# A change to a kernel

A Trainium2 kernel in Tile. Each change is traced through the code before it is run; then its result is given, and at the end why.

## The inputs

From the reference program:

~~~python
D_MODEL = 1024
BATCH = 1
SEQ = 256
DEPTH = 2
N_HEADS_A = 8
HEAD_DIM_A = 64
D_A = N_HEADS_A * HEAD_DIM_A
ATTN_PATTERNS = ((128, 1), (512, 4), (2048, 16))
ATTN_BLOCK = 128
NUM_BUCKETS = 32
MAX_DISTANCE = 2048
N_HEADS_M = 4
HEAD_DIM_M = 128
D_M = N_HEADS_M * HEAD_DIM_M
CONV_K = 4
MLSTM_CHUNK = 128
P_IN = 3 * D_A + 2 * D_M
D_FF = 2816
N_EXPERTS = 8
TOP_K = 2
D_FF_E = 3584
N_DENSE = (DEPTH + 1) // 2
N_MOE = DEPTH // 2
ALPHA = (2.0 * DEPTH) ** 0.25
BETA = (8.0 * DEPTH) ** -0.25
LN_EPS = 1e-5
CONV_CH = D_MODEL // 4
CONV_WIDTH = 31
MOBA_HEADS = 4
MOBA_HEAD_DIM = D_MODEL // 16
MOBA_WIDTH = MOBA_HEADS * MOBA_HEAD_DIM
MOBA_BLOCK = 256
MOBA_TOPK = 3
MOBA_Q_CHUNK = 64
GLA_HEADS = 4
GLA_WIDTH = D_MODEL // 2
GLA_DV = GLA_WIDTH // GLA_HEADS
GLA_DK = GLA_DV // 2
GLA_GATE_RANK = 16
GLA_TAU = 16.0
GLA_CHUNK = 32
MIX_WIDTH = CONV_CH + MOBA_WIDTH + GLA_WIDTH
FFN_CONV_WIDTH = 3
NORM_EPS = 1e-6
NEG_INF = -1e30
COL_A = 2 * CONV_CH
COL_B = 3 * MOBA_WIDTH
def setup_inputs(seed=0):
    out = dict(first_inputs(seed))
    for name, value in second_inputs(seed + 1).items():
        if name != "x":
            out[name + "_2"] = value
    return out
def setup_inputs(seed=0):
    import zlib
    import numpy as np
    out = dict(_drawn_inputs(seed))
    spreads = {}
    factors = {'b_gate': 8.0,
     'conv_b': 2.947,
     'm_norm_g': 6.485,
     'router_b': 7.921,
     'conv_b_2': 2.705,
     'conv_ln_b_2': 6.216,
     'gla_gate_b_2': 2.734,
     'ffn_conv_b_2': 3.057}
    for name, (base, spread) in spreads.items():
        noise = np.random.default_rng([zlib.crc32(name.encode()), seed]).standard_normal(out[name].shape)
        drawn = base * np.exp(spread * noise) if base else spread * noise
        out[name] = __import__('jax').numpy.asarray(drawn.astype(out[name].dtype))
    for name, factor in factors.items():
        out[name] = (out[name] * factor).astype(out[name].dtype)
    return out
~~~

## The kernel

This version passes the check below. Parts that the changes do not touch are left out, as marked.

~~~python
import math
from contextlib import ExitStack, nullcontext
from itertools import islice
import numpy as np
import concourse.bass as bass
import concourse.tile as tile
from concourse import mybir
F32 = mybir.dt.float32
F32R = mybir.dt.float32r
I32 = mybir.dt.int32
U32 = mybir.dt.uint32
AF = mybir.ActivationFunctionType
OP = mybir.AluOpType
AX = mybir.AxisListType
P = 128
D = 1024
KD = D // P
T = 256
TB = T // P
DEPTH = 2
D_A = 512
H_A, HD_A = 8, 64
H_M, HD_M = 4, 128
N_BUCKETS, MAX_DIST = 32, 2048
PATTERNS = ((128, 1), (512, 4), (2048, 16))
D_FF = 2816
N_E, D_E = 8, 3584
SLOTS = 128
ALPHA = (2.0 * DEPTH) ** 0.25
LN_EPS = 1e-5
NORM_EPS = 1e-6
CONV_W = 31
CHUNK = 32
BIG = 1e30
WCOLS = 2048
FIRST_CUTS = [(0, 3), (3, 3), (6, 2)]
RAW, HL = 5, 3
SLOT = 3
LATER = 5
SHIFT = 8
OFFSETS = (40, 8, 16, 24)
SOON, FIRST, LAST = 70, 200, -200
class Pair:
    def __init__(self, hi, lo):
        self.parts = hi, lo
    def tokens(self, b, k):
        return tuple(t[:, b, k] for t in self.parts)
    def row(self, k):
        return tuple(t[:, :, k] for t in self.parts)
    def blocks(self, k0, n, b=slice(None)):
        return tuple(t[:, b, k0:k0 + n] for t in self.parts)
class Weights:
    def __init__(self, name, lead, r0, c0, shape):
        self.name, self.lead, self.r0, self.c0, self.shape = name, lead, r0, c0, shape
    def __getitem__(self, s):
        r, c = s if isinstance(s, tuple) else (s, slice(None))
        r0, r1, _ = r.indices(self.shape[0])
        c0, c1, _ = c.indices(self.shape[1])
        return Weights(self.name, self.lead, self.r0 + r0, self.c0 + c0, (r1 - r0, c1 - c0))
class Store:
    NAMES = ("w_in", "w_gate", "w_br_a", "w_br_m", "w_o", "ffn_w13", "ffn_w2", "exp_w13", "exp_w2",
             "w_in_2", "w_out_2", "ffn_w_up_2", "ffn_w_down_2")
    def __init__(self, nc, data):
        self.data, self.blocks, self.used = data, {}, 0
        self.size = sum(data[n].size for n in self.NAMES)
        self.ap = nc.dram_tensor("in_weights_dram", (self.size,), F32, kind="ExternalInput").ap()
    def matrix(self, name, *lead):
        return Weights(name, lead, 0, 0, self.data[name].shape[len(lead):])
    def block(self, w):
        key = w.name, w.lead, w.r0, w.c0, w.shape
        if key not in self.blocks:
            self.blocks[key] = self.used
            self.used += w.shape[0] * w.shape[1]
        n = w.shape[0] * w.shape[1] // P
        return bass.AP(tensor=self.ap.tensor, offset=self.ap.offset + self.blocks[key], ap=[[n, P], [1, n]])
    def array(self):
        out = np.empty(self.size, np.float32)
        for (name, lead, r0, c0, (r, c)), at in self.blocks.items():
            part = self.data[name][lead][r0:r0 + r, c0:c0 + c]
            out[at:at + r * c] = part.reshape(r // P, P, c).transpose(1, 0, 2).reshape(-1)
        assert self.used == self.size
        return out
class Net:
    def __init__(self, ctx, tc, a):
        self.tc, self.nc, self.a, self.ctx = tc, tc.nc, a, ctx
        nc = self.nc
        pool = lambda name, **k: ctx.enter_context(tc.tile_pool(name=name, **k))
# ... lines 88 to 92 left out
        self.pt = pool("tp", bufs=4, space=bass.MemoryType.PSUM)
        self.places, self.hold = [], []
        self.att = 3
        self.xs = self.xp.tile([P, 2, TB, KD, P], F32R, name="xs")
        self.xT = Pair(self.xs[:, 0], self.xs[:, 1])
        self.X = self.xp.tile([P, TB, D], F32, name="X")
        x = a["x"].rearrange("o (b p) d -> p (o b) d", p=P)
        self.ident = self.cp.tile([P, P], F32, name="ident")
        with tc.high_priority(1000):
            nc.sync.dma_start(self.ident, a["c_ident"])
            for b in range(TB):
# ... lines 104 to 106 left out
        self.nhalf = self.cp.tile([P, 8], F32, name="nhalf")
        nc.vector.memset(self.nhalf, -0.5)
        self.ones = self.cp.tile([P, P], F32, name="ones")
        nc.vector.memset(self.ones, 1.0)
    def mm(self):
        return self.pm.tile([P, 512], F32, name="mm")
    def tp(self):
        return self.pt.tile([P, 512], F32, name="tp")
    def split(self, hi, lo, src, after=None):
        act = self.nc.scalar.copy(hi, src)
        with self.tc.issue_after(after.ins) if after else nullcontext():
            dve = self.nc.vector.tensor_sub(lo, src, hi.bitcast(F32))
        self.last_split = act, dve
        return dve
    def behind(self):
        stack = ExitStack()
        for i in (*self.last_split, self.last_mm):
            stack.enter_context(self.tc.issue_after(i.ins))
        return stack
    def load(self, src, kb, n):
        place = self.places.pop(0) if self.places else None
        raw = place() if place else self.wp.tile([P, WCOLS], F32, name="raw", bufs=RAW)
        with self.tc.high_priority(SOON):
            self.last_load = self.nc.sync.dma_start(raw[:, :kb * n], self.a["weights"].block(src))
        return raw
    def weights(self, src, kb, n):
        raw = self.load(src, kb, n)
        with self.tc.high_priority(SOON):
            hi = self.wp.tile([P, WCOLS + SHIFT], F32R, name="whi")
            lo = self.wp.tile([P, WCOLS + SHIFT], F32R, name="wlo")
            self.split(hi[:, :kb * n], lo[:, :kb * n], raw[:, :kb * n], self.hold.pop(0) if self.hold else None)
        self.last_weights = self.last_split
        def part(k, s=slice(0, n)):
            return tuple(t[:, k * n + s.start:k * n + s.stop] for t in (hi, lo))
        return part
    def scratch(self):
        t = self.wp.tile([P, WCOLS], F32, name="scratch", tag="raw", bufs=RAW)
        return t.rearrange("p (b d) -> p b d", b=TB)
    def mul3(self, out, lhs, rhs, start, stop):
        mm = self.nc.tensor.matmul
        mm(out, lhs[0], rhs[0], start=start, stop=False)
        mm(out, lhs[0], rhs[1], start=False, stop=False)
        self.last_mm = mm(out, lhs[1], rhs[0], start=False, stop=stop)
    def gemm_t(self, w, xT, done, n=256):
        K, N = w.shape
        kb = K // P
        for c in range(0, N, n):
            part = self.weights(w[:, c:c + n], kb, n)
            for f in range(0, n // P, 2):
                bank = self.mm().rearrange("p (f t) -> p f t", t=T)
                for j in range(2):
                    s = slice((f + j) * P, (f + j + 1) * P)
                    for k in range(kb):
                        self.mul3(bank[:, j].rearrange("p (b t) -> p b t", b=TB), part(k, s), xT.row(k),
                                  k == 0, k == kb - 1)
                done(c // P + f, bank)
    def gemm(self, w, xT, kb=4, n=512, cuts=None, tail=2):
        K, N = w.shape
        nn = N // n
        ps = [[self.mm()[:, :n] for _ in range(nn)] for _ in range(TB)]
        cuts = cuts or [(k, kb) for k in range(0, K // P, kb)]
        groups = [[c] for c in cuts[:-tail]] + [cuts[-tail:]]
        first, last = cuts[0][0], sum(cuts[-1]) - 1
        for group in groups:
            work = []
            for k0, m in group:
                part = self.weights(w[k0 * P:(k0 + m) * P, :], m, N)
                work += [(k0 + k, k, part) for k in range(m)]
            for b in range(TB):
                todo = [(j, *w) for j in range(nn) for w in work] if group is groups[-1] else \
                    [(j, *w) for w in work for j in range(nn)]
                for j, kk, k, part in todo:
# ... lines 179 to 181 left out
    def gemm_pair(self, wa, wg, xT):
        ws = [self.weights(w, KD, 256) for w in (wa, wg)]
        banks = []
        for b in range(TB):
            bank = self.mm()
            for j, part in enumerate(ws):
                for k in range(KD):
                    self.mul3(bank[:, j * 256:(j + 1) * 256], xT.tokens(b, k), part(k), k == 0, k == KD - 1)
            banks.append(bank)
        return banks
    def act(self, *args, **kw):
        i = self.nc.scalar.activation(*args, **kw)
        self.last_act = i
        return i
    def new_pair(self, pool, name, n, tags=None):
        tags = tags or (name + "h", name + "l")
        return Pair(*(pool.tile([P, TB, n, P], F32R, name=name + c, tag=g) for c, g in zip("hl", tags)))
    def store(self, pair, k0, src):
        self.split(*pair.blocks(k0, src.shape[1]), src.rearrange("p k (b t) -> p b k t", b=TB))
    def transposed(self, xT, k0, b, src, n=4):
        bank = self.tp()
        for j in range(n):
            self.nc.tensor.transpose(bank[:, j * P:(j + 1) * P], src[:, j * P:(j + 1) * P], self.ident)
        self.split(*xT.blocks(k0, n, b), bank[:, :n * P].rearrange("p (j t) -> p j t", t=P))
    def rsqrt(self, out, var, eps, more=None):
        n = var.shape[1]
        v = self.sp.tile([P, 8], F32, name="rs_in")
        if more is None:
            self.nc.vector.tensor_scalar(v[:, :n], var, eps, None, op0=OP.add)
        else:
            self.nc.vector.tensor_scalar(v[:, :n], var, eps, more, op0=OP.add, op1=OP.add)
        self.last_pow = self.nc.gpsimd.tensor_tensor(out, v[:, :n], self.nhalf[:, :n], op=OP.pow)
    def row_bcast(self, pool, name, src, n, tag=None):
        t = pool.tile([P, n], F32, name=name, tag=tag or name)
        self.nc.gpsimd.dma_start(t, bass.AP(tensor=src.tensor, offset=src.offset, ap=[[0, P], [1, n]]))
        return t
    def rows_into(self, dst, src, queue=None):
        (queue or self.nc.gpsimd).dma_start(dst, bass.AP(tensor=src.tensor, offset=src.offset, ap=[[0, P], [1, dst.shape[1]]]))
    def columns(self, pool, name, rows):
        out, steps = self.column_steps(pool, name, rows)
        for load, turn in steps:
            turn(load())
        return out
    def column_steps(self, pool, name, rows):
        n = sum(r.shape[0] for r in rows)
        out = pool.tile([P, n], F32, name=name)
# ... lines 228 to 230 left out
        for c0 in range(0, n, P):
            part = flat[c0:c0 + P]
            m = len(part)
            def load(part=part, m=m):
                raw = self.sp.tile([P, P], F32, name="rows")
                i = 0
                while i < m:
                    r, r0 = part[i]
                    j = i
                    while j < m and part[j][0] is r:
                        j += 1
                    self.nc.gpsimd.dma_start(raw[i:j], r[r0:r0 + j - i])
                    i = j
                return raw
            def turn(raw, c0=c0, m=m):
                bank = self.tp()
                self.nc.tensor.transpose(bank[:, :m], raw[:m], self.ident[:m, :m])
                self.nc.vector.tensor_copy(out[:, c0:c0 + m], bank[:, :m])
            steps.append((load, turn))
        return out, steps
    def first_xT(self):
        xT = self.xT
        for b in range(TB):
            for k in range(0, KD, 4):
                self.transposed(xT, k, b, self.X[:, b, k * P:(k + 4) * P])
        return xT
    def moments(self, b, mv=None):
        nc, X = self.nc, self.X
        st = self.sp.tile([P, 2, 6], F32, name="ln_st")
        for j in range(2):
            nc.vector.bn_stats(st[:, j], X[:, b, j * 512:(j + 1) * 512])
        if mv is None:
            mv = self.sp.tile([P, 2], F32, name="ln_mv")
        nc.vector.bn_aggr(mv, st)
        return mv
    def layer_norm(self, G, B, b, xT=None, mv=None):
        nc, X = self.nc, self.X
        if mv is None:
            mv = self.moments(b)
        rs = self.sp.tile([P, 1], F32, name="ln_rs")
        self.rsqrt(rs, mv[:, 1:2], LN_EPS)
        for j in range(2):
            s = slice(j * 512, (j + 1) * 512)
            nc.vector.scalar_tensor_tensor(X[:, b, s], X[:, b, s], mv[:, 0:1], G[:, s], op0=OP.subtract, op1=OP.mult)
            nc.vector.scalar_tensor_tensor(X[:, b, s], X[:, b, s], rs, B[:, s], op0=OP.mult, op1=OP.add)
            if xT is not None:
                self.transposed(xT, 4 * j, b, X[:, b, s])
    def rms(self, G, b, out, xT=None, store=None):
        nc, X = self.nc, self.X
        ss = self.sp.tile([P, 2], F32, name="rms_ss")
        for j in range(2):
            s = slice(j * 512, (j + 1) * 512)
            nc.scalar.activation(out[:, s], X[:, b, s], AF.Square, scale=1.0 / math.sqrt(D), accum_out=ss[:, j:j + 1])
        rs = self.sp.tile([P, 1], F32, name="rms_rs")
        self.rsqrt(rs, ss[:, 0:1], NORM_EPS, ss[:, 1:2])
        for j in range(2):
            s = slice(j * 512, (j + 1) * 512)
            nc.vector.scalar_tensor_tensor(out[:, s], X[:, b, s], rs, G[:, s], op0=OP.mult, op1=OP.mult)
            if xT is not None:
                self.transposed(xT, 4 * j, b, out[:, s])
            if store is not None:
                nc.sync.dma_start(store[:, s], out[:, s])
    def residual(self, ps, b, alpha):
        for j in range(2):
            s = slice(j * 512, (j + 1) * 512)
            if alpha == 1.0:
                self.nc.vector.tensor_add(self.X[:, b, s], self.X[:, b, s], ps[b][j])
            else:
                self.nc.vector.scalar_tensor_tensor(self.X[:, b, s], self.X[:, b, s], alpha, ps[b][j],
                                                    op0=OP.mult, op1=OP.add)
    def bias_rows(self, pool):
        nc, a = self.nc, self.a
        rb = pool.tile([N_BUCKETS + 1, H_A], F32, name="rb")
        nc.vector.memset(rb, 1.0)
        nc.gpsimd.dma_start(rb[:N_BUCKETS], a["rel_bias"])
        hot = pool.tile([N_BUCKETS + 1, 384], F32, name="hot", tag="att_p", bufs=self.att)
        nc.gpsimd.dma_start(hot, a["c_bucket"])
        J = pool.tile([P, P], F32, name="J", tag="att_pT", bufs=self.att)
        nc.gpsimd.dma_start(J, a["c_flip"])
        def rest():
            bank = self.tp()
            nc.tensor.matmul(bank[:H_A, :384], rb, hot, start=True, stop=True)
            row = pool.tile([H_A, 384], F32, name="row", tag="att_p", bufs=self.att)
            nc.vector.tensor_scalar(row, bank[:H_A, :384], -1.0, None, op0=OP.mult)
            dr = self.dram.tile([H_A, 384], F32, name="rowd")
            nc.gpsimd.dma_start(dr, row)
            hank = [pool.tile([P, 4, T], F32, name="hank", tag=g) for g in ("yah", "yal")]
            for i, t in enumerate(hank):
                nc.gpsimd.dma_start(t, bass.AP(tensor=dr.tensor, offset=dr.offset + i * 4 * 384,
                                               ap=[[1, P], [384, 4], [1, T]]))
            return J, hank
        return rest
    def bias_table(self, J, hank):
        nc = self.nc
        for h in range(0, H_A, 2):
            bank = self.tp()
            nc.tensor.matmul(bank, J, hank[h // 4][:, h % 4:h % 4 + 2].rearrange("p h k -> p (h k)"), start=True, stop=True)
            nc.scalar.copy(self.Tb[:, h:h + 2].rearrange("p h k -> p (h k)"), bank)
    def softmax_pair(self, pool, qT, kT, blk, biases):
        nc = self.nc
        S = [self.tp() for _ in range(2)]
# ... lines 332 to 336 left out
        for i in range(2):
            p = pool.tile([P, 384], F32, name="att_p", bufs=self.att)
            nc.vector.tensor_add(p[:, 0:128], S[i][:, 0:128], biases[i][:, 128:256])
            nc.vector.tensor_add(p[:, 128:384], S[i][:, 128:384], biases[i])
            mn = pool.tile([P, 2], F32, name="att_mn", bufs=4)
# ... lines 342 to 345 left out
    def exp_head(self, p, mn, den):
        nc = self.nc
        nc.scalar.activation(p[:, 0:128], p[:, 0:128], AF.Exp, bias=mn[:, 0:1], scale=-1.0, accum_out=den[:, 0:1])
        self.last_exp = nc.scalar.activation(p[:, 128:384], p[:, 128:384], AF.Exp, bias=mn[:, 1:2], scale=-1.0,
                                             accum_out=den[:, 1:2])
    def transpose_p(self, pool, p):
        nc = self.nc
        bank = self.tp()
        for j in range(3):
            nc.tensor.transpose(bank[:, j * P:(j + 1) * P], p[:, j * P:(j + 1) * P], self.ident)
        pT = pool.tile([P, 3, P], F32, name="att_pT", bufs=self.att)
        nc.scalar.copy(pT.rearrange("p j q -> p (j q)"), bank[:, :384])
        return pT
    def dilated(self, pool, qT, kT, v, yT):
        nc = self.nc
        Y = None
        for blk in range(H_A // 2):
            heads = self.softmax_pair(pool, qT, kT, blk, [self.Tb[:, 2 * blk + i] for i in range(2)])
            pTs = []
            for p, mn in heads:
                den = pool.tile([P, 2], F32, name="att_den", bufs=4)
# ... lines 367 to 372 left out
            if blk % 2 == 0:
                Y = self.tp().rearrange("p (b t) -> p b t", t=T)
# ... lines 375 to 381 left out
    def mlstm_conv(self, pool, prm, xm):
        nc = self.nc
        cw = lambda j, h: prm[:, 16 + j * 4 + h:17 + j * 4 + h]
        xc = pool.tile([P, H_M, T], F32, name="t4a")
# ... lines 386 to 391 left out
        sg = pool.tile([P, H_M * T], F32, name="sg", tag="t4b")
# ... lines 393 to 397 left out
    def mlstm(self, pool, par, xm, xc, zg):
# ... lines 399 to 401 left out
        A, B = self.rank2
        qk = pool.tile([P, 2, H_M, T], F32, name="mqk")
        vT = pool.tile([P, H_M, T], F32, name="vT", tag="t4b")
# ... lines 405 to 412 left out
        v1 = pool.tile([P, TB, H_M, HD_M + 1], F32, name="v1")
# ... lines 414 to 423 left out
        kt = pool.tile([P, H_M, P], F32, name="kw")
# ... lines 425 to 429 left out
        R = pool.tile([4, 4, T], F32, name="rows4")
# ... lines 431 to 441 left out
        m1 = pool.tile([4, 1], F32, name="m1")
# ... lines 443 to 448 left out
        iw = pool.tile([4, P], F32, name="iw")
# ... lines 450 to 453 left out
        emn = pool.tile([P, TB, 4], F32, name="emn")
        nc.vector.tensor_copy(emn.rearrange("p b h -> p (b h)"), ep[:, :8])
        Dx = pool.tile([P, TB, H_M, P], F32, name="t4c")
# ... lines 457 to 466 left out
        qs = pool.tile([P, H_M, P], F32, name="qs")
# ... lines 468 to 470 left out
        C = pool.tile([P, H_M, HD_M + 1], F32, name="Cst")
# ... lines 472 to 476 left out
        st = pool.tile([P, TB, H_M, P], F32, name="t4a")
# ... lines 478 to 484 left out
        ym = pool.tile([P, TB, H_M, HD_M], F32, name="ym", tag="t4c")
        yT = self.new_pair(pool, "ym", 4, ("xm", "t4b"))
        for b in range(TB):
            banks = []
            den = pool.tile([P, H_M], F32, name="m_den", bufs=2)
            mv = pool.tile([P, H_M, 2], F32, name="m_mv", bufs=2)
            for h in range(0, H_M, 2):
# ... lines 492 to 499 left out
                for j in range(2):
                    s6 = pool.tile([P, 6], F32, name="m_s6", bufs=4)
# ... lines 502 to 505 left out
            var = pool.tile([P, H_M], F32, name="m_var", bufs=2)
            nc.vector.tensor_mul(var, mv[:, :, 1], den)
            nc.vector.tensor_mul(var, var, den)
            rs = pool.tile([P, H_M], F32, name="m_rs", bufs=2)
# ... lines 510 to 518 left out
    def mixer_params(self, l):
        nc, a, pool = self.nc, self.a, self.b1p
        rows = lambda t: t.rearrange("(r c) -> r c", c=P)
        prm, ((load, turn),) = self.column_steps(pool, "prm", [rows(a["b_gate"][l]),
                                                               a["conv_w"][l].rearrange("j (b c) -> (j b) c", c=P),
                                                               rows(a["conv_b"][l])])
        par = {"prm": prm}
        raw = load()
        wm = par["wm"] = pool.tile([P, 3, H_M, P], F32, name="wm")
# ... lines 528 to 530 left out
        w8 = pool.tile([P, 12, 8], F32, name="wif8")
        nc.gpsimd.dma_start(w8, a["w_if"][l].rearrange("(b p) e -> p b e", p=P))
        wif = par["wif"] = pool.tile([P, 12, 36], F32, name="wif")
        nc.vector.memset(wif, 0.0)
        bif = par["bif"] = pool.tile([36, 1], F32, name="bif")
        for i in range(2):
            nc.gpsimd.dma_start(bif[32 * i:32 * i + 4], a["b_if"][l, 4 * i:4 * i + 4].rearrange("(h o) -> h o", o=1))
        def gates():
            for i in range(2):
                nc.vector.tensor_copy(wif[:, :, 32 * i:32 * i + 4], w8[:, :, 4 * i:4 * i + 4])
        return par, lambda: turn(raw), gates
    def mixer(self, l, xT, par):
        nc, a, tc = self.nc, self.a, self.tc
        w_in = a["weights"].matrix("w_in", l)
        with tc.tile_pool(name=f"mix{l}", bufs=1) as pool:
            zg = pool.tile([P, TB, D_A], F32, name="zg")
# ... lines 547 to 551 left out
            xm = pool.tile([P, H_M, 3 + T], F32, name="xm")
# ... lines 553 to 568 left out
            qT = pool.tile([P, 4, T], F32, name="a_q")
            kT = pool.tile([P, 4, T], F32, name="a_k")
            v = pool.tile([P, TB, D_A], F32, name="a_v", tag="rows4")
# ... lines 572 to 582 left out
            gate_m = pool.tile([P, 8, T], F32, name="gate_m", tag="mqk")
            gates = [pool.tile([P, 4, T], F32, name="gate_a", tag=g) for g in ("t4a", "v1")]
            gates += [gate_m[:, 0:4], gate_m[:, 4:8]]
            def gate_out(f, bank):
                for j in range(2):
                    nc.scalar.activation(gates[f // 4][:, f % 4 + j], bank[:, j], AF.Identity,
                                         bias=prm[:, f + j:f + j + 1])
            self.gemm_t(a["weights"].matrix("w_gate", l), xT, gate_out)
            G = self.row_bcast(pool, "G", a["ln_g"][l, 0], D, tag="a_q")
            B = self.row_bcast(pool, "B", a["ln_b"][l, 0], D, tag="a_k")
# ... lines 593 to 596 left out
            def branch(i):
                def out(f, bank):
                    g = gates[2 * i + f // 4][:, f % 4:f % 4 + 2]
                    nc.vector.tensor_mul(g, g, bank)
                    if i:
                        g0 = gates[f // 4][:, f % 4:f % 4 + 2]
                        nc.vector.tensor_add(g0, g0, g)
                        self.store(mT, f, g0)
                return out
# ... lines 606 to 614 left out
    def ffn(self, xT):
# ... lines 616 to 618 left out
        with tc.tile_pool(name="ffn", bufs=1) as pool:
            hT = self.new_pair(pool, "h", nb)
            for f in range(0, nb, 2):
                s = pool.tile([P, 2, T], F32, name="sil", bufs=2)
# ... lines 623 to 631 left out
                def out(_, bank):
                    nc.vector.tensor_mul(s, s, bank)
                    self.store(hT, f, s)
                self.gemm_t(wg, xT, out)
            G = self.row_bcast(pool, "G", a["ln_g"][0, 1], D)
            B = self.row_bcast(pool, "B", a["ln_b"][0, 1], D)
# ... lines 638 to 644 left out
    def router_params(self):
        nc, a = self.nc, self.a
        self.rw = self.cp.tile([P, KD, N_E], F32, name="rw8")
        nc.gpsimd.dma_start(self.rw, a["router_w"][0].rearrange("(k p) e -> p k e", p=P))
        self.rb8 = self.row_bcast(self.cp, "rb8", a["router_b"][0], N_E)
        self.strict = self.cp.tile([P, P], F32, name="strict")
        nc.gpsimd.dma_start(self.strict, a["c_strict"])
        self.iota = self.cp.tile([P, SLOTS], F32, name="iota")
        nc.gpsimd.dma_start(self.iota, a["c_iota"])
    def router(self, pool, xT):
        nc = self.nc
        rw2 = self.sp.tile([P, KD, 2, N_E], F32R, name="rw2", tag="rows")
        with self.tc.issue_after(self.last_weights[0].ins), self.tc.issue_after(self.last_weights[1].ins):
            self.split(rw2[:, :, 0], rw2[:, :, 1], self.rw)
        rb, strict, iota = self.rb8, self.strict, self.iota
        gate = pool.tile([P, TB, N_E], F32, name="r_gate")
        sel = pool.tile([P, TB, N_E], F32, name="r_sel")
        rank = pool.tile([P, TB, N_E], F32, name="r_rank")
        for b in range(TB):
# ... lines 664 to 670 left out
            lg = pool.tile([P, N_E], F32, name="r_lg", bufs=2)
            nc.vector.tensor_add(lg, both[:, 0], rb)
            nc.vector.tensor_add(lg, lg, both[:, 1])
            top = pool.tile([P, 8], F32, name="r_top", bufs=2)
            nc.vector.max(top, lg)
            ix = pool.tile([P, 8], U32, name="r_ix", bufs=2)
            nc.vector.max_index(ix, top, lg)
            fx = pool.tile([P, 8], F32, name="r_fx", bufs=2)
            nc.vector.tensor_copy(fx, ix)
            w = pool.tile([P, 2], F32, name="r_w", bufs=2)
            e = pool.tile([P, 1], F32, name="r_e", bufs=2)
# ... lines 682 to 686 left out
            s2 = pool.tile([P, 2, N_E], F32, name="r_s2", bufs=2)
# ... lines 688 to 699 left out
        top = pool.tile([1, 8], F32, name="r_cmax")
        cnt = pool.tile([1, 8], F32, name="r_cnt")
        nc.vector.tensor_copy(cnt, rp[0:1, 16:24])
        nc.vector.max(top, cnt)
        most = pool.tile([1, 8], I32, name="r_most")
        nc.vector.tensor_copy(most, top)
        return gate, sel, rank, iota, most
    def place(self, pool, pair, sel, rank, iota):
        nc = self.nc
        pl = pool.tile([P, TB, 2, SLOTS], F32R, name="place", bufs=1)
        for j in range(2):
            e = 2 * pair + j
            for b in range(TB):
                self.last_place = nc.vector.tensor_scalar(pl[:, b, j], iota, rank[:, b, e:e + 1], sel[:, b, e:e + 1],
                                                          op0=OP.is_equal, op1=OP.mult)
        return pl
    def place_t(self, pool, pl):
        nc = self.nc
        plT = pool.tile([SLOTS, 2, T], F32R, name="placeT", bufs=2)
        bank = self.tp()
        for j in range(2):
            for b in range(TB):
                o = (j * TB + b) * P
                nc.tensor.transpose(bank[:, o:o + P], pl[:, b, j].bitcast(F32), self.ident)
        nc.scalar.copy(plT.rearrange("p j t -> p (j t)"), bank)
        return plT
    def gather(self, pl, Xs, xg, ks):
        nc = self.nc
        for k in ks:
            for i in range(2):
                bank = self.tp()
                for kk in range(2):
                    f = slice((k + kk) * P, (k + kk + 1) * P)
                    for b in range(TB):
                        nc.tensor.matmul(bank[:, kk * 256:kk * 256 + 256], Xs[i][:, b, f],
                                         pl[:, b].rearrange("p j s -> p (j s)"), start=b == 0, stop=b == TB - 1)
                dst = xg[i][:, k:k + 2].rearrange("p k j s -> p (k j s)")
                if i:
                    nc.vector.tensor_copy(dst, bank)
                else:
                    nc.scalar.copy(dst, bank)
    def experts(self, pool, Xs, gate, sel, rank, iota, later=None, first=True):
        nc, a = self.nc, self.a
        pairs, nk, half = {}, D_E // P, [None]
        def prepare(pair, ks=range(0, KD, 2)):
            pl = self.place(pool, pair, sel, rank, iota)
            n, at = 2 * KD * SLOTS, OFFSETS[pair]
            xg = [pool.tile([P, n + max(OFFSETS) + 8], F32R, name=name)[:, at:at + n].rearrange(
                "p (k j s) -> p k j s", k=KD, j=2) for name in ("xgh", "xgl")]
            self.gather(pl, Xs, xg, ks)
            pairs[pair] = xg, pl, self.place_t(pool, pl) if len(ks) == KD // 2 else None
        def rest():
            xg, pl, _ = pairs[0]
            self.gather(pl, Xs, xg, range(4, KD, 2))
            pairs[0] = xg, pl, self.place_t(pool, pl)
        def up(e, c):
            w13, xg, j = a["weights"].matrix("exp_w13", 0, e), pairs[e // 2][0], e % 2
            bank = self.mm()
            for k0 in range(0, KD, 4):
                if k0 and half[0]:
                    half.pop(0)()
                    half.append(None)
                part = self.weights(w13[k0 * P:(k0 + 4) * P, c:c + 512], 4, 512)
                for k in range(4):
                    kk = k0 + k
                    self.mul3(bank, (xg[0][:, kk, j], xg[1][:, kk, j]), part(k), kk == 0, kk == KD - 1)
            return bank
        def turn(s):
            bank = self.tp()
            for i in range(4):
                nc.tensor.transpose(bank[:, i * P:(i + 1) * P], s[:, i * P:(i + 1) * P], self.ident)
            h = pool.tile([P, 2, 4, SLOTS], F32R, name="e_h", bufs=2)
            self.split(h[:, 0], h[:, 1], bank.rearrange("p (i s) -> p i s", s=SLOTS))
            return h
        def down(e, c, h, ps):
            w2 = a["weights"].matrix("exp_w2", 0, e)
            k0 = c // P
            cuts = [(0, 2), (2, 2)]
            if e == N_E - 1 and k0 + 4 == nk:
                cuts = [(0, 2), (2, 1), (3, 1)]
            for k1, m in cuts:
                r = (k0 + k1) * P
                part = self.weights(w2[r:r + m * P], m, D)
                for k in range(m):
                    i = k1 + k
                    for n in range(2):
                        self.mul3(ps[n], (h[:, 0, i], h[:, 1, i]), part(k, slice(n * 512, (n + 1) * 512)),
                                  k0 + i == 0, k0 + i == nk - 1)
        def finish(e, ps):
            plT, j = pairs[e // 2][2], e % 2
            last = e == N_E - 1
            def ready(n):
                tags = ("e_sil", "e_sil") if last and n else ("e_yh", "e_yl")
                y = [pool.tile([SLOTS, 512], F32R, name="e_y", tag=g, bufs=1 + (g == "e_sil")) for g in tags]
                self.split(*y, ps[n])
                return y
            def add(n, b, yh, yl):
                out = self.tp()
                t, s = slice(b * P, (b + 1) * P), slice(n * 512, (n + 1) * 512)
                nc.tensor.matmul(out, plT[:, j, t], yh, start=True, stop=False)
                nc.tensor.matmul(out, plT[:, j, t], yl, start=False, stop=True)
                nc.vector.scalar_tensor_tensor(self.X[:, b, s], out, gate[:, b, e:e + 1], self.X[:, b, s],
                                               op0=OP.mult, op1=OP.add)
            if last:
                ys = [ready(n) for n in range(2)]
                for b in range(TB):
                    for n in range(2):
                        add(n, b, *ys[n])
            else:
                for n in range(2):
                    y = ready(n)
                    for b in range(TB):
                        add(n, b, *y)
            if later:
                later(e)
        prepare(0, range(0, 4, 2))
        half[0] = rest
        if first:
            self.hold = [None, self.last_place, self.last_place]
        last, done, ps = None, None, None
        for e in range(N_E):
# ... lines 821 to 825 left out
            for c in range(0, D_E, 512):
                s = pool.tile([SLOTS, 512], F32, name="e_sil", bufs=2)
# ... lines 828 to 840 left out
                last = e, c, s
                if later and c == 2048 and e > LATER:
                    later(e)
        with self.tc.high_priority(FIRST):
            h = turn(last[2])
        down(*last[:2], h, ps)
        finish(N_E - 1, ps)
    def moe(self, xT):
        nc, a, tc = self.nc, self.a, self.tc
        with tc.tile_pool(name="moe", bufs=1) as pool:
            gate, sel, rank, iota, most = self.router(pool, xT)
            Xs = [self.xs[:, i].rearrange("p b k t -> p b (k t)") for i in range(2)]
            for b in range(TB):
                for j in range(2):
                    h = slice(j * 512, (j + 1) * 512)
                    self.split(Xs[0][:, b, h], Xs[1][:, b, h], self.X[:, b, h])
            for b in range(TB):
                nc.scalar.mul(self.X[:, b], self.X[:, b], ALPHA)
            steps = []
            def later(e):
                if e == LATER:
                    steps.extend(self.block2_consts())
                for turn in [t for t in steps if t[0] is None]:
                    turn[2](turn[1])
                    steps.remove(turn)
                for i in range(min(2, len(steps)) if e >= LATER else 0):
                    load, turn = steps[i]
                    steps[i] = (None, load(), turn)
            def spare(pool, name, bufs=1):
                return lambda: pool.tile([P, WCOLS], F32, name="early", tag=name, bufs=bufs)
            kinds = {"e": spare(pool, "slot", SLOT), "g": spare(pool, "ln_gb"), "c": spare(self.b2p, "consts2"),
                     "d": spare(self.b2p, "gains2"), ".": None}
            turns = ".eee..gcd" + "....eeegcd" * 24 + "....eeeg" * 9 + "....eee" * 3
            self.places = [kinds[k] for k in turns]
            self.experts(pool, Xs, gate, sel, rank, iota, later)
            self.places = []
            gb = pool.tile([P, 2, D], F32, name="ln_gb")
            G, B = gb[:, 0], gb[:, 1]
            with tc.issue_after(self.last_load.ins):
                self.rows_into(G, a["ln_g"][1, 1], nc.sync)
                self.rows_into(B, a["ln_b"][1, 1], nc.sync)
                self.next_gains(0, nc.sync)
            with tc.high_priority(FIRST):
                mv = self.moments(0)
            n = nc.values_load(most[0:1, 0:1], min_val=0, max_val=T)
            with tc.If(n > SLOTS):
                rank2 = pool.tile([P, TB, N_E], F32, name="r_rank2")
                nc.vector.tensor_scalar(rank2, rank, -float(SLOTS), None, op0=OP.add)
                self.experts(pool, Xs, gate, sel, rank2, iota, first=False)
                self.moments(0, mv)
            with tc.high_priority(FIRST):
                for b in range(TB):
                    self.layer_norm(G, B, b, mv=None if b else mv)
    def conformer_conv(self, pool, hp, prm):
        nc = self.nc
        cw = lambda j, c: prm[:, 2 * j + c:2 * j + c + 1]
        o = 2 * CONV_W
        acc = pool.tile([P, 2, T], F32, name="cf_acc")
        for c in range(2):
            nc.vector.tensor_scalar(acc[:, c], hp[:, c, 0:T], cw(0, c), prm[:, o + c:o + c + 1], op0=OP.mult, op1=OP.add)
        todo = iter([(j, c) for j in range(1, CONV_W) for c in range(2)])
        def more(n):
            for j, c in islice(todo, n):
                nc.vector.scalar_tensor_tensor(acc[:, c], hp[:, c, j:j + T], cw(j, c), acc[:, c], op0=OP.mult, op1=OP.add)
        return acc, more
    def conformer_norm(self, pool, acc, prm, yT):
# ... lines 907 to 913 left out
        xn = pool.tile([P, TB, 2 * P], F32, name="cf_xn")
        for b in range(TB):
            src = tk[:, b * 256:(b + 1) * 256]
            s6 = pool.tile([P, 6], F32, name="cf_s6", bufs=2)
            mv = pool.tile([P, 2], F32, name="cf_mv", bufs=2)
            rs = pool.tile([P, 1], F32, name="cf_rs", bufs=2)
            nc.vector.bn_stats(s6, src)
            nc.vector.bn_aggr(mv, s6)
            self.rsqrt(rs, mv[:, 1:2], LN_EPS)
            nc.vector.tensor_scalar(xn[:, b], src, mv[:, 0:1], rs, op0=OP.subtract, op1=OP.mult)
        bk = self.tp()
        for c in range(2):
# ... lines 926 to 933 left out
    def moba(self, pool, qT, kT, v):
        nc = self.nc
        den = pool.tile([P, 4, TB], F32, name="mb_den")
        O = self.tp().rearrange("p (b h e) -> p b h e", b=TB, h=4)
# ... lines 938 to 948 left out
    def moba_norm(self, pool, den, O, g, yT):
        nc = self.nc
        nc.vector.reciprocal(den, den)
        sq = pool.tile([P, 8, 64], F32, name="mb_sq", tag="g_sq")
        nc.scalar.activation(sq.rearrange("p c e -> p (c e)"), O.rearrange("p b h e -> p (b h e)"), AF.Square, scale=0.125)
        ss = pool.tile([P, 8], F32, name="mb_ss")
        nc.vector.tensor_reduce(ss, sq, axis=AX.X, op=OP.add)
        dn = pool.tile([P, TB, 4], F32, name="mb_dn")
# ... lines 957 to 960 left out
        rs = pool.tile([P, 8], F32, name="mb_rs")
# ... lines 962 to 973 left out
    def gla_decay(self, pool, gtok, gw, prm):
# ... lines 975 to 979 left out
        gT = pool.tile([16, T], F32, name="g_gT", tag="cf_xn")
# ... lines 981 to 984 left out
        xb = pool.tile([P, 2 * T], F32, name="g_xb")
# ... lines 986 to 988 left out
        ax = pool.tile([P, 2 * T], F32, name="g_ax")
# ... lines 990 to 999 left out
        eG = pool.tile([P, 2, T], F32, name="g_eG")
# ... lines 1001 to 1006 left out
    def gla(self, pool, qk, v, decay, gain, more):
# ... lines 1008 to 1021 left out
        kt = pool.tile([P, TB, 2 * P], F32, name="g_kt")
        nc.scalar.copy(kt.rearrange("p b f -> p (b f)"), bank)
        nck = T // CHUNK
        S = pool.tile([P, 2, nck, P], F32, name="g_S")
# ... lines 1026 to 1041 left out
        yc = pool.tile([P, TB, 4 * P], F32, name="g_y")
        for hh in range(2):
# ... lines 1044 to 1046 left out
            for b in range(TB):
                t = slice(b * P, (b + 1) * P)
                for c in range(2):
                    i = (b * 2 + c) * P
                    nc.tensor.matmul(bank[:, i:i + P], kg[r, c, t], qg[r, c, t], start=True, stop=True)
            nc.vector.copy_predicated(self.attn[:, hh], self.gmask, bank)
            O = self.tp()
            for b in range(TB):
                for c in range(2):
                    h, i = 2 * c + hh, (b * 2 + c) * P
                    nc.tensor.matmul(O[:, i:i + P], self.attn[:, hh, i:i + P], v[:, b, h * P:(h + 1) * P],
                                     start=True, stop=False)
                    for g in range(4):
                        k = b * 4 + g
                        nc.tensor.matmul(O[g * CHUNK:(g + 1) * CHUNK, i:i + P], qg[r, c, k * CHUNK:(k + 1) * CHUNK],
                                         S[r, c, k], start=False, stop=True)
            sq = pool.tile([P, 4, P], F32, name="g_sq")
            nc.scalar.activation(sq.rearrange("p h e -> p (h e)"), O, AF.Square, scale=1.0 / math.sqrt(P))
            more((8, 4)[hh])
            ss = pool.tile([P, 4], F32, name="g_ss", bufs=2)
            nc.vector.tensor_reduce(ss, sq, axis=AX.X, op=OP.add)
            rs = pool.tile([P, 4], F32, name="g_rs", bufs=2)
# ... lines 1069 to 1076 left out
    def mixer2(self, l):
        nc, a, tc = self.nc, self.a, self.tc
        prm = self.par2[l][0]
        G, mg, gg, gw = self.gains
        w = a["weights"].matrix("w_in_2", l)
        with tc.tile_pool(name=f"mix2{l}", bufs=1) as pool:
            hT = self.xT
            hn = self.scratch()
            with tc.high_priority(FIRST):
                for b in range(TB):
                    self.rms(G, b, hn[:, b], hT)
            yT = self.new_pair(pool, "y", KD)
            gtok = pool.tile([P, TB, 16], F32, name="gtok")
            vg = pool.tile([P, TB, 512], F32, name="g_v")
            ps = self.gemm(w[:, 1792:2320], hT, n=264, cuts=FIRST_CUTS, tail=3)
            for b in range(TB):
                nc.scalar.copy(vg[:, b, 0:264], ps[b][0])
                nc.scalar.copy(vg[:, b, 264:512], ps[b][1][:, 0:248])
                nc.scalar.copy(gtok[:, b], ps[b][1][:, 248:264])
            hp = pool.tile([P, 2, CONV_W - 1 + T], F32, name="hp")
            nc.vector.memset(hp[:, :, 0:CONV_W - 1], 0.0)
            hv = hp[:, :, CONV_W - 1:]
            def conv_in(f, bank):
                if f == 0:
                    nc.scalar.copy(hv, bank)
                else:
                    sg = pool.tile([P, 2, T], F32, name="sg")
                    self.act(sg, bank, AF.Sigmoid)
                    nc.vector.tensor_mul(hv, hv, sg)
            self.gemm_t(w[:, 0:512], hT, conv_in)
            cy, more = self.conformer_conv(pool, hp, prm)
            more(6)
            decay = self.gla_decay(pool, gtok, gw, prm)
            more(6)
            qk = pool.tile([P, 2, 2, T], F32, name="g_qk")
            self.gemm_t(w[:, 1280:1792], hT, lambda f, bank: nc.scalar.copy(qk[:, f // 2], bank))
            yc = self.gla(pool, qk, vg, decay, gg, more)
            qT = pool.tile([P, 2, T], F32, name="b_q")
            kT = pool.tile([P, 2, T], F32, name="b_k")
            self.gemm_t(w[:, 512:768], hT, lambda f, bank: nc.scalar.mul(qT, bank, -0.125))
            self.gemm_t(w[:, 768:1024], hT, lambda f, bank: nc.scalar.copy(kT, bank))
            vb = pool.tile([P, TB, 256], F32, name="b_v")
            ps = self.gemm(w[:, 1024:1280], hT, kb=8, n=256, tail=1)
            for b in range(TB):
                nc.scalar.copy(vb[:, b], ps[b][0])
            heads = self.moba(pool, qT, kT, vb)
            ps = self.gemm(w[:, 2320:2832], hT)
            rg = pool.tile([P, TB, 512], F32, name="rg")
# ... lines 1125 to 1138 left out
    def ffn2(self, l):
        nc, a, tc = self.nc, self.a, self.tc
        G = self.gain
# ... lines 1142 to 1144 left out
        with tc.tile_pool(name=f"ffn2{l}", bufs=1) as pool:
# ... lines 1146 to 1153 left out
            def conv(f, bank, y):
                for j in range(2):
                    c = lambda i: prm[:, i * 44 + f + j:i * 44 + f + j + 1]
                    nc.scalar.activation(y[:, j], bank[:, j], AF.Identity, bias=c(3), scale=c(2))
                    nc.vector.scalar_tensor_tensor(y[:, j, 1:], bank[:, j, :T - 1], c(1), y[:, j, 1:], op0=OP.mult, op1=OP.add)
                    nc.vector.scalar_tensor_tensor(y[:, j, 2:], bank[:, j, :T - 2], c(0), y[:, j, 2:], op0=OP.mult, op1=OP.add)
            for f in range(0, nb, 2):
                s = pool.tile([P, 2, T], F32, name="sil", bufs=2)
                g = pool.tile([P, 2, T], F32, name="gat", bufs=2)
                wa, wg = w[:, f * P:(f + 2) * P], w[:, D_FF + f * P:D_FF + (f + 2) * P]
                def up(_, bank):
                    conv(f, bank, s)
                    nc.scalar.activation(s, s, AF.Silu)
                def out(_, bank):
                    conv(nb + f, bank, g)
                    nc.vector.tensor_mul(s, s, g)
                    self.store(uT, f, s)
                if f == 0:
                    u = pool.tile([P, TB, 512], F32, name="u", tag="u")
# ... lines 1173 to 1188 left out
    def block1_consts(self, pool):
        nc, a = self.nc, self.a
        lmask = self.sp.tile([P, P], F32, name="lmask", tag="rows")
        nc.gpsimd.dma_start(lmask, a["c_lmask"])
        self.masks = pool.tile([P, 2, P], F32R, name="masks")
        def masks():
            nc.scalar.copy(self.masks[:, 0], self.ident)
            nc.scalar.copy(self.masks[:, 1], lmask)
        A = pool.tile([36, T], F32, name="rank2_a")
        B = pool.tile([36, H_M, T], F32, name="rank2_b")
# ... lines 1199 to 1203 left out
        self.rst128 = pool.tile([4, T], F32, name="rst128")
        nc.vector.memset(self.rst128, 1.0)
        nc.vector.memset(self.rst128[:, 0:T:P], 0.0)
        self.Tb = pool.tile([P, H_A, T], F32, name="Tb")
        return masks
    def block2_consts(self):
        nc, a, pool = self.nc, self.a, self.b2p
        c = pool.tile([P, WCOLS], F32, name="consts2")
        self.causal, self.rst32 = c[:, 0:T], c[:, T:3 * T]
        self.attn = c[:, 768:1792].rearrange("p (h c) -> p h c", h=TB)
        self.gains2 = pool.tile([P, WCOLS], F32, name="gains2")
# ... lines 1215 to 1217 left out
        self.gmask = pool.tile([P, 4 * P], U32, name="gmask")
# ... lines 1219 to 1231 left out
    def next_gains(self, l, queue=None):
        a, t = self.a, self.gains2
        gw = t[0:16, 1792:2048]
        self.nc.gpsimd.dma_start(gw, a["gla_gate_w_2"][l])
        self.gains = t[:, 0:D], t[:, D:D + 256], t[:, D + 256:1792], gw
        for dst, name in zip(self.gains, ("norm_mix_g_2", "moba_out_g_2", "gla_out_g_2")):
            self.rows_into(dst, a[name][l], queue)
    def run(self, out, stop=None, start=0):
        nc, tc = self.nc, self.tc
        o = out.rearrange("o (b p) d -> p (o b) d", p=P)
        self.dram = self.ctx.enter_context(tc.tile_pool(name="dram", bufs=1, space=bass.MemoryType.DRAM))
        def dump():
            for b in range(TB):
                nc.sync.dma_start(o[:, b], self.X[:, b])
        with tc.tile_pool(name="b1", bufs=1) as pool:
# ... lines 1247 to 1261 left out
        with tc.tile_pool(name="b2", bufs=1) as self.b2p:
# ... lines 1263 to 1269 left out
        with tc.tile_pool(name="fin", bufs=1) as pool:
            G = self.row_bcast(pool, "G", self.a["final_g_2"], D)
            y = pool.tile([P, TB, D], F32, name="y_out")
            for b in range(TB):
                self.rms(G, b, y[:, b], store=o[:, b])
def constants():
# ... lines 1276 to 1291 left out
    key = np.arange(T)[None, :]
# ... lines 1293 to 1295 left out
    return {
# ... lines 1297 to 1304 left out
        "c_gmask": np.tile(((s <= t) & (s // CHUNK == t // CHUNK)).astype(np.uint32), (1, 4)),
    }
def build(tc, a, out, stop=None):
    with ExitStack() as ctx:
        Net(ctx, tc, a).run(out, stop)
_INS = ["x", "rel_bias", "w_in", "w_gate", "b_gate", "conv_w", "conv_b", "w_qk_m", "w_v_m", "w_if", "b_if",
# ... lines 1311 to 1314 left out
def kernel(**inputs):
# ... lines 1316 to 1322 left out
    for n, v in data.items():
        arrays[f"in_{n}_dram"] = v
        a[n] = nc.dram_tensor(f"in_{n}_dram", v.shape, mybir.dt.from_np(v.dtype), kind="ExternalInput").ap()
    out = nc.dram_tensor("out_0_dram", (1, T, D), F32, kind="ExternalOutput").ap()
# ... lines 1327 to 1332 left out
~~~

## The check

Each version is built for the chip and then run in the instruction-level simulator with its race detector on. The run must end, and the outputs must be finite and agree with the reference within bounds. A version can fail by a data race, a semaphore race, a deadlock, NaN or inf, wrong values, a read of memory that it has not written, or a refusal by the build. The simulator fills memory that was never written with NaN and refuses most reads of bytes that still belong to an earlier tile. Tile gives a tile its slot at its first write; tiles of one tag take their slots in the order in which the code first writes them, while other ready work may be reordered; a deadlock over slots is found when the kernel is built.

## Change 1, to the kernel above

~~~diff
--- before.py
+++ after.py
@@ -92,6 +92,7 @@
         self.pm = pool("mm", bufs=4, space=bass.MemoryType.PSUM)
         self.pt = pool("tp", bufs=4, space=bass.MemoryType.PSUM)
         self.places, self.hold = [], []
+        self.kept, self.raws = {}, {}
         self.att = 3
         self.xs = self.xp.tile([P, 2, TB, KD, P], F32R, name="xs")
         self.xT = Pair(self.xs[:, 0], self.xs[:, 1])
@@ -130,7 +131,10 @@
             self.last_load = self.nc.sync.dma_start(raw[:, :kb * n], self.a["weights"].block(src))
         return raw
     def weights(self, src, kb, n):
-        raw = self.load(src, kb, n)
+        key = src.name, src.lead, src.r0, src.c0, src.shape
+        if key in self.kept:
+            return self.kept.pop(key)
+        raw = self.raws.pop(key, None) or self.load(src, kb, n)
         with self.tc.high_priority(SOON):
             hi = self.wp.tile([P, WCOLS + SHIFT], F32R, name="whi")
             lo = self.wp.tile([P, WCOLS + SHIFT], F32R, name="wlo")
@@ -139,6 +143,12 @@
         def part(k, s=slice(0, n)):
             return tuple(t[:, k * n + s.start:k * n + s.stop] for t in (hi, lo))
         return part
+    def ahead(self, src, kb, n, split):
+        key = src.name, src.lead, src.r0, src.c0, src.shape
+        if split:
+            self.kept[key] = self.weights(src, kb, n)
+        else:
+            self.raws[key] = self.load(src, kb, n)
     def scratch(self):
         t = self.wp.tile([P, WCOLS], F32, name="scratch", tag="raw", bufs=RAW)
         return t.rearrange("p (b d) -> p b d", b=TB)
@@ -738,7 +748,7 @@
                     nc.vector.tensor_copy(dst, bank)
                 else:
                     nc.scalar.copy(dst, bank)
-    def experts(self, pool, Xs, gate, sel, rank, iota, later=None, first=True):
+    def experts(self, pool, Xs, gate, sel, rank, iota, later=None, first=True, end=None):
         nc, a = self.nc, self.a
         pairs, nk, half = {}, D_E // P, [None]
         def prepare(pair, ks=range(0, KD, 2)):
@@ -844,6 +854,8 @@
         with self.tc.high_priority(FIRST):
             h = turn(last[2])
         down(*last[:2], h, ps)
+        if end:
+            end()
         finish(N_E - 1, ps)
     def moe(self, xT):
         nc, a, tc = self.nc, self.a, self.tc
@@ -872,8 +884,12 @@
                      "d": spare(self.b2p, "gains2"), ".": None}
             turns = ".eee..gcd" + "....eeegcd" * 24 + "....eeeg" * 9 + "....eee" * 3
             self.places = [kinds[k] for k in turns]
-            self.experts(pool, Xs, gate, sel, rank, iota, later)
-            self.places = []
+            def end():
+                self.places = []
+                w = a["weights"].matrix("w_in_2", 0)[:, 1792:2320]
+                for i, (k, m) in enumerate(FIRST_CUTS):
+                    self.ahead(w[k * P:(k + m) * P, :], m, 528, i == 0)
+            self.experts(pool, Xs, gate, sel, rank, iota, later, end=end)
             gb = pool.tile([P, 2, D], F32, name="ln_gb")
             G, B = gb[:, 0], gb[:, 1]
             with tc.issue_after(self.last_load.ins):
@@ -888,9 +904,11 @@
                 nc.vector.tensor_scalar(rank2, rank, -float(SLOTS), None, op0=OP.add)
                 self.experts(pool, Xs, gate, sel, rank2, iota, first=False)
                 self.moments(0, mv)
+            self.hn = self.scratch()
             with tc.high_priority(FIRST):
                 for b in range(TB):
                     self.layer_norm(G, B, b, mv=None if b else mv)
+                    self.rms(self.gains[0], b, self.hn[:, b], self.xT)
     def conformer_conv(self, pool, hp, prm):
         nc = self.nc
         cw = lambda j, c: prm[:, 2 * j + c:2 * j + c + 1]
@@ -1081,10 +1099,11 @@
         w = a["weights"].matrix("w_in_2", l)
         with tc.tile_pool(name=f"mix2{l}", bufs=1) as pool:
             hT = self.xT
-            hn = self.scratch()
-            with tc.high_priority(FIRST):
-                for b in range(TB):
-                    self.rms(G, b, hn[:, b], hT)
+            if l:
+                hn = self.scratch()
+                with tc.high_priority(FIRST):
+                    for b in range(TB):
+                        self.rms(G, b, hn[:, b], hT)
             yT = self.new_pair(pool, "y", KD)
             gtok = pool.tile([P, TB, 16], F32, name="gtok")
             vg = pool.tile([P, TB, 512], F32, name="g_v")
~~~

### Trace

1. The diff, hunk by hunk.
 - `__init__`: two dicts, `kept` and `raws`. No memory is allocated.
 - `weights`: forms a key, returns a kept closure, or uses a preloaded raw tile, or calls `load`. Tags `raw`, `whi`, `wlo`.
 - `ahead`: stores either a split part or only a loaded raw tile under the key.
 - `experts`: new argument `end`, called after the last `down` and before the last `finish`.
 - `moe`: `end` clears `self.places` and prefetches three cuts of `w_in_2`; after the `If`, `hn` comes from tag `raw`, and `rms` writes `self.xT`.
 - `mixer2`: the norm runs only for `l` nonzero.

2. Do the prefetch keys meet the lookups? `end` forms `matrix("w_in_2", 0)[:, 1792:2320]`, lead `(0,)`, c0 1792, and the slices `w[k*P:(k+m)*P, :]`: r0 0 with shape (384, 528), r0 384 with (384, 528), r0 768 with (256, 528). `mixer2` with l=0 passes `w[:, 1792:2320]` and `cuts=FIRST_CUTS` to `gemm`, which calls `self.weights(w[k0 * P:(k0 + m) * P, :], m, N)` with N = 2·264 = 528. Name, lead, r0, c0 and shape are equal for all three. The first is popped from `kept`, the other two from `raws`. Widths are 1584, 1584 and 1056 columns, all within 2048. The closure keeps n = 528, the value `gemm` would have given.
 With l=1 the lead is `(1,)`, so nothing stale is returned.

3. Is the store's size count upset? `block` adds to `used` once per key. Each of the three keys is still reached through one `load`, only earlier, and `array()` fills by the same dict. `assert self.used == self.size` sees the same sum. If a tile object tested false in `pop(key, None) or ...`, the block would be loaded again at the same offset with the same data, so the values would hold either way.

4. `self.places` and `hold`. `end` empties `places` before its first `load`, so the three prefetches take tag `raw` in the outer pool `wp`, not a tile of `moe`'s pool that closes before `mixer2`. No load follows between the old clearing point and the new one: `finish` calls `ready`, `add` and `later`, and `later` loads columns, not weights. `hold` had three entries, popped by the first three `weights` calls of expert 0; the prefetch finds it empty.

5. Tag `raw`, RAW = 5, by hand. First writes in code order: A0 (cut 0), A1, A2, then the branch's raws, then `hn`, then mixer2's later loads. A0 is read by its split at once and is free again. A1 and A2 stay live until `gemm` in `mixer2`. Inside the branch three slots remain. Each expert `weights` call loads one raw and splits it, so one live tile at a time is enough. After the branch: A1, A2, `hn`, two spare.
 Does anything that frees A1 come before something that needs it? The split of A1 needs a `whi` slot, no raw slot; `hn` needs only one of three free slots. Slots are taken from a free pool at first write, so a pinned A1 does not block a turn. No cycle is formed here.

6. Tags `whi` and `wlo`; their `bufs` line is left out. What do the printed lines require? `gemm` with `tail=3` makes one group of all three cuts, and within it the order is j outside the work list, with both b afterwards, so all three parts are live together. The passing kernel therefore has at least three slots. The kept part pins one across the `If`; at least two remain. In `experts`, `up` takes part k0=0, issues its twelve `mul3` matmuls, then part k0=4; `rest()` runs between these two. `down` takes a part and uses it before taking the next. One live part suffices, two allow overlap. Lines 821 to 825 and 828 to 840 are left out; the printed helpers give no third live part.
 Afterwards, `mixer2` needs kept + A1 + A2, three slots, with the branch's parts released. This closes.

7. The last expert and the prefetched split. `weights` for A0 writes `hi`, `lo` with the scalar copy and vector subtract, needing a slot freed by the matmuls of `down`, which are already written and depend on `h` and earlier parts only. `finish` reads `ps` banks and does not feed those matmuls. No loop.

8. `self.last_load` now names the load of A2 instead of the last expert's load. `rows_into(G, ..., nc.sync)` and the gains are put behind it on the SP queue. A2's load waits for a raw slot, released by splits that read neither `ln_gb` nor the gains. So the later DMAs are delayed, not locked.

9. Is `self.gains[0]` valid when `rms` reads it in `moe`? `next_gains(0, nc.sync)` runs before the `If`, assigns `self.gains` and writes D columns of `gains2` from `norm_mix_g_2[0]`. `mixer2` unpacks `G` from the same tuple, so the gain is the same. Tile orders the read after the DMA by its access history.

10. `self.xT` is a view of `self.xs`, and `Xs` is another view of the same tile. The branch's `gather` reads `Xs`, and `rms` overwrites it through `transposed`. Can the write go first? The `rms` calls stand after the `If` block, which is scheduled as one unit, and both views belong to one tile, so the write after read is tracked. Gathers of the first `experts` call are also earlier in the history. `rms` for b=0 writes only `[:, 0, ...]`, and b=1 the rest, so all 2·8 blocks are written before the gemm.

11. X values. `layer_norm(b)` writes both halves of `X[:, b]`, then `rms(b)` squares them and reads them again; this is the order the old code had, now interleaved per block. Block 1's norm does not touch block 0. `hn[:, b]` is written by Square in full (both halves) and then by the gain product before the transposes, so no unwritten byte is read. Operands: Square from SBUF on ScalarE, `pow` on GpSimd from SBUF, transposes into `tp` PSUM banks with ScalarE and VectorE evacuating; the Trainium skill says GpSimd cannot touch PSUM, and here it reads only `v` and `nhalf`.

12. Removed code in `mixer2`: for l=0 `hn` is now undefined. Its printed uses are only inside the moved call; lines 1125 to 1138 are left out and cannot be checked. `hT = self.xT` remains. In `run`, lines 1263 to 1269 are left out too, so what stands between `moe` and `mixer2(0)` is unseen.

13. `last_split` for `behind()`: after the move it is the split of `rms`'s last transpose until `gemm` splits A1. A kept part does not refresh `last_weights`, but the A1 and A2 splits do before later users. Edges point backward only.

14. Weighing. The riskiest new access is the part and the two raw tiles held across the `If`, whose branch uses the same tags. It closes through RAW = 5 leaving three slots and the three-cut group implying at least three `whi` slots, against one needed. The remaining doubt lies in unseen lines and in slot handling around the branch. No fault was followed to a failure, so the forecast is a pass.

Verdict before the run: it passes the check (chance of passing: 80 in 100).

### Result

The version deadlocked.

~~~text
DeadlockException: Deadlock detected!
Tile raw_13003 (needed by I-12967, BassTileConditionalBlock from kernel.py::902) is waiting for a slot of tag 'raw' (without tag= or offset=, a tile's tag is its name) of pool 'w' (bufs=5); only 2 of that tag's slots are held (by raw_12913, raw_12915), but this control-flow block can't start until as many are free as its body uses.
If the tiles on a line above must be live at the same time, raise bufs= for their tag or give some of them another tag.
  line 1346, in kernel: with tile.TileContext(nc) as tc:
~~~

## Trying a fix

The message says the conditional block cannot start until as many `raw` slots are free as its body uses; of five, two are held, by `raw_12913` and `raw_12915`. The unsplit second and third cuts from `end` fit these: their splits come in `mixer2`, after the `If`. The branch's `experts` has empty `self.places`, so its many loads rotate through all five; three free are too few. `self.ahead(..., i == 0)` set this off. The first cut's kept `whi` and `wlo` likewise cross the block, the same slip whatever their left-out count. A repair must keep all three cuts out of tags the body uses for as long as they are held across the block. Tag `slot` has three buffers and is untouched there, but its pool closes with `moe`, so the splits belong after the `If`, inside that pool.

~~~diff
--- before.py
+++ after.py
@@ -885,9 +885,11 @@
             turns = ".eee..gcd" + "....eeegcd" * 24 + "....eeeg" * 9 + "....eee" * 3
             self.places = [kinds[k] for k in turns]
+            def fetch(split):
+                w = a["weights"].matrix("w_in_2", 0)[:, 1792:2320]
+                for k, m in FIRST_CUTS:
+                    self.ahead(w[k * P:(k + m) * P, :], m, 528, split)
             def end():
-                self.places = []
-                w = a["weights"].matrix("w_in_2", 0)[:, 1792:2320]
-                for i, (k, m) in enumerate(FIRST_CUTS):
-                    self.ahead(w[k * P:(k + m) * P, :], m, 528, i == 0)
+                self.places = [kinds["e"] for _ in FIRST_CUTS]
+                fetch(False)
             self.experts(pool, Xs, gate, sel, rank, iota, later, end=end)
             gb = pool.tile([P, 2, D], F32, name="ln_gb")
@@ -910,4 +912,5 @@
                     self.layer_norm(G, B, b, mv=None if b else mv)
                     self.rms(self.gains[0], b, self.hn[:, b], self.xT)
+            fetch(True)
     def conformer_conv(self, pool, hp, prm):
         nc = self.nc
~~~

The three loads take the three `slot` buffers, leaving every `raw`, `whi` and `wlo` slot free for the block. `load` pops the places, so the branch sees an empty list. The splits after the norm release `slot` before `moe` closes and keep three parts, which the three-cut group in `mixer2` needs live anyway. No tag grows. The risk is a weight load, or another use of these tags, in the left-out lines between `moe` and `mixer2`; a pass is likely. Chance of passing: 82 in 100.

The patched version passed the check.

The build now orders the block, so holding no `raw` slot across the `If` cures this fault. The patch was not run on a chip. It gives up splitting the first cut before the branch; all three loads stay ahead of it. "the same slip whatever their left-out count" and "must keep all three cuts out" are unproven: no message named `whi` or `wlo`, and moving that part was not tested alone.

## Why change 1 failed

The message gives the rule that decides: a conditional block starts only when as many slots of a tag are free as its body uses. The block therefore waited for splits that stand after it. They could not come before it: each split first writes a `whi` and a `wlo` tile, and tiles of one tag are first written in code order, so the tiles of the body come first. In the kernel before the change every weight tile is split in the call that loads it, and `hn` is written after the `If`, so no `raw` tile is held across the block.

On a chip. The build stops while the instructions are being ordered, so no program exists and nothing reaches a chip.

The trace in hindsight. Step 5 went wrong: "Inside the branch three slots remain", with one live tile at a time enough. It assumed that the body takes slots one by one, as straight-line code does. Step 10 already had the opposing fact, that the `If` is "scheduled as one unit". With RAW = 5, two unsplit tiles and a body that loads far more than three, it pointed to the held slots before the run. The exact start rule is stated by the message.

Step 6 used the same reasoning for `whi` and `wlo`, "at least two remain", and that does not close the step either. The message does not name those tags, and the patched version holds no kept part across the `If`, so whether they would have blocked is not shown. Step 14 rested its pass on both counts.

To carry over. When a prefetch is written before a `tc.If` and read after it, count the slots it keeps in each tag that the body also uses. The block starts only when as many slots are free as its body uses, so one live tile at a time is not the measure.
